# A change to a kernel

A Trainium2 kernel in raw Bass. Each change is traced through the code before it is run; then its result is given, and at the end why.

## The inputs

From the reference program:

~~~python
D_MODEL = 1024
BATCH = 1
SEQ = 256
DEPTH = 2
N_MIXERS = 4
N_PER_MIXER = tuple((DEPTH - m + N_MIXERS - 1) // N_MIXERS for m in range(N_MIXERS))
PLE_DIM = 256
ROPE_THETA = 10000.0
EPS = 1e-6
Q_BLOCK = 128
D_FF = (-((-8 * D_MODEL) // 3) + 255) // 256 * 256
GLA_HEADS = 4
GLA_DK = D_MODEL // 2
GLA_DV = D_MODEL
GLA_HK = GLA_DK // GLA_HEADS
GLA_HV = GLA_DV // GLA_HEADS
GLA_RANK = 16
GLA_TAU = 16.0
GLA_CHUNK = 64
GLA_IN = 2 * GLA_DK + 2 * GLA_DV + 2 * GLA_RANK
DIFF_HEAD_DIM = 64
DIFF_HEADS = D_MODEL // (2 * DIFF_HEAD_DIM)
DIFF_IN = 3 * D_MODEL
SSD_D_INNER = 2 * D_MODEL
SSD_HEAD_DIM = 64
SSD_HEADS = SSD_D_INNER // SSD_HEAD_DIM
SSD_GROUPS = 8
SSD_STATE = 128
SSD_CONV = 5
SSD_CHUNK = 128
SSD_CONV_DIM = SSD_D_INNER + 2 * SSD_GROUPS * SSD_STATE
SSD_IN = SSD_D_INNER + SSD_CONV_DIM + 2 * SSD_HEADS
DIL_PAIRS = ((128, 1), (512, 4), (2048, 16))
DIL_GROUPS = len(DIL_PAIRS)
DIL_HEADS = 16
DIL_HEAD_DIM = 64
DIL_WIDTH = DIL_HEADS * DIL_HEAD_DIM
def setup_inputs(seed=0):
    out = dict(first_inputs(seed))
    for name, value in second_inputs(seed + 1).items():
        if name != "x":
            out[name + "_2"] = value
    return out
def setup_inputs(seed=0):
    import zlib
    import numpy as np
    out = dict(_drawn_inputs(seed))
    spreads = {}
    factors = {'ple_norm': 4.369,
     'gla_b_gate_f': 8.0,
     'gla_b_gate_b': 8.0,
     'diff_lam_q1': 4.683,
     'diff_lam_k1': 6.922,
     'diff_lam_q2': 3.745,
     'diff_lam_k2': 6.36,
     'norm_g_2': 4.069,
     'q_norm_g_2': 8.0,
     'k_norm_g_2': 8.0}
    for name, (base, spread) in spreads.items():
        noise = np.random.default_rng([zlib.crc32(name.encode()), seed]).standard_normal(out[name].shape)
        drawn = base * np.exp(spread * noise) if base else spread * noise
        out[name] = jnp.asarray(drawn.astype(out[name].dtype))
    for name, factor in factors.items():
        out[name] = (out[name] * factor).astype(out[name].dtype)
    return out
~~~

## The kernel

This version passes the check below. Parts that the changes do not touch are left out, as marked.

~~~python
import math
from contextlib import ExitStack
import numpy as np
import concourse.bass as bass
from concourse import mybir
from concourse.alu_op_type import AluOpType as ALU
F32 = mybir.dt.float32
F32R = mybir.dt.float32r
U32 = mybir.dt.uint32
ACT = mybir.ActivationFunctionType
AXX = mybir.AxisListType.X
P = 128
SEQ, D = 256, 1024
TT = SEQ // P
KT = D // P
NW = 512
EPS = 1e-6
FF = (-((-8 * D) // 3) + 255) // 256 * 256
FKT = FF // P
FT = FF // 256
PLE = 256
HALF = D // 2
GLA_H, GLA_HK, GLA_HV, GLA_C, GLA_R = 4, 128, 256, 64, 16
GLA_K = GLA_H * GLA_HK
DF_H, DF_HD = 8, 64
# ... lines 26 to 46 stand in the diff
    END.append(END[-1] + _n)
# ... lines 48 to 53 stand in the diff
T_BANKS = (4, 5, 6, 7)
class Count:
    def __init__(self, sem):
        self.sem, self.value, self.turn, self.rate = sem, {}, None, {}
    def up(self, name, by=1):
        self.value[name] = self.value.get(name, 0) + by
        return self.value[name]
    def wait(self, eng, name, value):
        if self.turn is not None:
            eng.wait_ge(self.sem(name), self.turn * self.rate[name] + value)
        elif value > 0:
            eng.wait_ge(self.sem(name), value)
    def enter(self, turn, rate):
        self.turn, self.rate, self.before = turn, rate, dict(self.value)
    def leave(self, turns):
        for name, value in self.value.items():
            step = value - self.before.get(name, 0)
# ... lines 71 to 73 left out
def build(nc, stream, x, p, cols_d, rows_d, consts_d, wgate_d, out):
    ctx = ExitStack()
    with ctx:
        def sb(name, shape, dt=F32, scope=ctx):
            return scope.enter_context(nc.sbuf_tensor(name, shape, dt))
        sems = {}
        def sem(name):
            if name not in sems:
                sems[name] = ctx.enter_context(nc.semaphore(name))
            return sems[name]
        bank = [ctx.enter_context(nc.psum_tensor(f"bank{b}", [P, NW], F32)) for b in range(8)]
# ... lines 85 to 88 left out
        X = (sb("x_hi", [P, KT, SEQ], F32R), sb("x_lo", [P, KT, SEQ], F32R))
        Y = (sb("y_hi", [P, KT, SEQ], F32R), sb("y_lo", [P, KT, SEQ], F32R))
# ... lines 91 to 101 left out
        ident = consts[:, K_ID:K_ID + P]
# ... lines 103 to 107 left out
        qkT = sb("gla_qkT", [P, 2, GLA_H * SEQ], scope=s)
# ... lines 109 to 136 left out
        dtok = sb("df_tok", [P, 2, TT, NW], scope=s)
        dsq = sb("df_sq", [P, TT, NW], scope=s)
# ... lines 139 to 143 left out
        dss = sb("df_ss", [P, 3, TT * 8], scope=s)
# ... lines 145 to 157 left out
        mtok = sb("mb_tok", [P, 2, TT, NW], scope=s)
        msq = sb("mb_sq", [P, TT, NW], scope=s)
        mT = sb("mb_qkT", [P, 2, KT, SEQ], scope=s)
        mv = sb("mb_v", [P, TT, D], scope=s)
        mz = sb("mb_z", [P, TT, D], scope=s)
        mgain = sb("mb_gain", [P, 2], scope=s)
        mss = sb("mb_ss", [P, 3, TT * 8], scope=s)
# ... lines 165 to 175 stand in the diff
        @block.sync
        def _(sp):
            sp.dma_start(h[:, :, :], x.rearrange("(t p) d -> p t d", p=P)).then_inc(sem("x_in"), 16)
            sp.dma_start(consts[:, :], consts_d).then_inc(sem("consts_in"), 16)
            sp.dma_start(cols[:, :], cols_d).then_inc(sem("cols_in"), 16)
# ... lines 181 to 184 left out
            sp.dma_start(rows[:, :], rows_d.to_broadcast([P, N_ROWS])).then_inc(sem("rows_in"), 16)
# ... lines 186 to 192 left out
            for half in range(2):
                sp.wait_ge(sem("h_new"), 28 + 2 * (half + 1))
                sp.dma_start(out.rearrange("(t p) d -> p t d", p=P)[:, :, half * HALF:(half + 1) * HALF],
                             h[:, :, half * HALF:(half + 1) * HALF]).then_inc(sem("out_done"), 16)
            sp.wait_ge(sem("out_done"), 32)
        @block.gpsimd
        def _(pool):
            c = Count(sem)
            def power(src, mean, dst, n, scale, gain=None):
                nc.gpsimd.tensor_scalar(mean, src, scale, EPS, ALU.mult, ALU.add).then_inc(sem("pool_step"), 1)
                c.wait(pool, "pool_step", c.up("pool_step"))
                last = nc.gpsimd.tensor_tensor(dst, mean, neg_half[:, 0:n], ALU.pow)
                if gain is not None:
                    last.then_inc(sem("pool_step"), 1)
                    c.wait(pool, "pool_step", c.up("pool_step"))
                    last = nc.gpsimd.tensor_scalar(dst, dst, gain, None, ALU.mult)
                return last
            def row_norm(j):
# ... lines 211 to 213 left out
                c.wait(pool, "pool_step", c.up("pool_step"))
                power(ms[:, j, 0, :], ms[:, j, 1, :], rstd[:, j, :], TT, 1.0 / D).then_inc(sem("rstd"), 1)
            nc.gpsimd.memset(neg_half[:, :], -0.5).then_inc(sem("pool_step"), 1)
            c.wait(pool, "pool_step", c.up("pool_step"))
# ... lines 218 to 225 left out
            for t in range(4):
                pool.wait_ge(sem("df_ss"), TT * (t + 1))
                power(dss[:, 0, :], dss[:, 1, :], dss[:, 2, :], TT * 8, 1.0 / DF_HD).then_inc(sem("df_rstd"), 1)
# ... lines 229 to 235 left out
                pool.wait_ge(sem("mb_ss"), TT * (t + 1))
                power(mss[:, 0, :], mss[:, 1, :], mss[:, 2, :], TT * 8, 1.0 / MB_HD).then_inc(sem("mb_rstd"), 1)
        @block.scalar
        def _(act):
            c = Count(sem)
            pos = [0]
            A = nc.scalar.activation
            def split_to(end):
                for u in range(pos[0], min(end, UNITS)):
                    c.wait(act, f"raw{u % RAW}", 16 * (u // RAW + 1))
                    if u >= RING:
                        c.wait(act, "w_used", u - RING + 1)
                    w = 256 if u == 0 else 2 * NW
                    A(whi[:, u % RING, 0:w], raw[:, u % RAW, 0:w], ACT.Copy).then_inc(sem("w_hi"), 1)
                pos[0] = max(pos[0], min(end, UNITS))
            def lhs_hi(dst, gain, banks):
                for b in banks:
                    c.wait(act, "lhs_filled", c.up("lhs_filled"))
                    kt = 2 * (b - T_BANKS[0])
                    for k in range(2):
                        scale = 1.0 if gain is None else gain(kt + k)
                        last = A(dst[0][:, kt + k, :], bank[b][:, k * SEQ:(k + 1) * SEQ], ACT.Copy, scale=scale)
                    last.then_inc(sem("lhs_hi"), 1)
# ... lines 259 to 262 left out
                    act.wait_ge(sem("h_new"), 4 * (j - 1) + 2 * (half + 1))
# ... lines 264 to 268 left out
            def next_lhs(j, dst, tile):
                first = tile + 1
# ... lines 271 to 276 left out
            def evacuate(tile, j, dst, width, signal, func=ACT.Copy, scale=None):
                split_to(END[tile + 1] + AHEAD)
                act.wait_ge(sem("rstd"), j + 1)
                c.wait(act, "w_used", END[tile + 1])
                for t in range(TT):
                    A(dst(t), bank[2 * (tile % 2) + t][:, 0:width], func,
                      scale=(scale if scale is not None else rstd[:, j, :])[:, t:t + 1]).then_inc(sem(signal), 1)
# ... lines 284 to 328 left out
            def ffn(n, src):
# ... lines 330 to 332 left out
                def tile(t):
                    split_to(END[t + 1] + AHEAD)
                    c.wait(act, "w_used", END[t + 1])
                    for k in range(TT):
                        A(sg[:, (t - tin) % 2, k, :], bank[2 * (t % 2) + k][:, 0:256], ACT.Silu,
                          scale=rstd[:, j, k:k + 1]).then_inc(sem("ffn_silu"), 1)
# ... lines 339 to 380 left out
            for t in range(6):
                dst = (lambda k, t=t: dtok[:, t % 2, k, :]) if t < 4 else \
# ... lines 383 to 395 left out
                if t < 4:
                    if t:
                        act.wait_ge(sem("df_ss"), TT * t)
                    act.wait_ge(sem("df_in"), TT * (t + 1))
                    for k in range(TT):
                        A(dsq[:, k, :], dtok[:, t % 2, k, :], ACT.Square).then_inc(sem("df_sq"), 1)
            def df_exp(hd):
# ... lines 403 to 405 left out
                for m in range(2):
                    for q in range(TT):
                        A(dp[:, hd % 2, m, q, :], bank[T_BANKS[2 * (hd % 2) + m]][:, q * SEQ:(q + 1) * SEQ], ACT.Exp,
                          scale=DF_HD ** -0.5, bias=dstat[:, hd % 2, 4 + 2 * m + q:5 + 2 * m + q],
                          accum_out=dstat[:, hd % 2, 8 + 2 * m + q:9 + 2 * m + q]).then_inc(sem("df_exp"), 1)
            def df_copy(hd):
# ... lines 412 to 414 left out
                A(daT[:, hd % 2, :], bank[hd % 2][:, :], ACT.Copy).then_inc(sem("df_aT"), 1)
            act.wait_ge(sem("df_lam"), 2)
            A(lam[:, 2:4], lam[:, 0:2], ACT.Exp).then_inc(sem("df_lamexp"), 1)
            df_exp(0)
            for hd in range(DF_H):
# ... lines 420 to 422 left out
                if hd % 4 == 3:
                    act.wait_ge(sem("df_av"), hd + 1)
                    g = hd // 4
                    for q in range(TT):
                        A(do[:, q, g * NW:(g + 1) * NW], bank[2 + q][:, :], ACT.Copy).then_inc(sem("df_o"), 1)
            for g in range(2):
# ... lines 429 to 432 left out
                for q in range(TT):
                    A(dsq[:, q, :], do[:, q, g * NW:(g + 1) * NW], ACT.Square).then_inc(sem("df_osq"), 1)
            lhs_hi(X, lambda kt: cols[:, C_DF:C_DF + 1], T_BANKS)
            ffn(1, Y)
            def conv_tile(t):
                split_to(END[t + 1] + AHEAD)
                c.wait(act, "w_used", END[t + 1])
                for k in range(TT):
                    A(cact[:, (t - CV_IN) % 2, k, 0, :], bank[2 * (t % 2) + k][:, 2 * P:3 * P], ACT.Copy,
                      scale=rstd[:, 6, k:k + 1])
                    A(cact[:, (t - CV_IN) % 2, k, 1, :], bank[2 * (t % 2) + k][:, 3 * P:4 * P], ACT.Silu,
                      scale=rstd[:, 6, k:k + 1]).then_inc(sem("cv_act"), 1)
# ... lines 445 to 448 left out
            with act.Fori(0, 2) as i:
                c.enter(i, {"w_used": 8, "w_hi": 8, "cv_act": 4, **{f"raw{r}": 32 for r in range(RAW)}})
                conv_tile(CV_IN + 3)
                conv_tile(CV_IN + 4)
                c.leave(2)
# ... lines 454 to 501 stand in the diff
            c = Count(sem)
            pos = [0]
            V = nc.vector
            def split_to(end):
                for u in range(pos[0], min(end, UNITS)):
                    c.wait(dve, "w_hi", u + 1)
                    w = 256 if u == 0 else 2 * NW
                    V.tensor_tensor(wlo[:, u % RING, 0:w], raw[:, u % RAW, 0:w],
                                    whi[:, u % RING, 0:w].bitcast(F32), ALU.subtract).then_inc(sem("w_lo"), 1)
                pos[0] = max(pos[0], min(end, UNITS))
            def lhs_lo(dst, gain, banks):
                for b in banks:
                    c.wait(dve, "lhs_hi", c.up("lhs_hi"))
                    kt = 2 * (b - T_BANKS[0])
                    if gain is None:
                        V.tensor_tensor(dst[1][:, kt:kt + 2, :], bank[b][:, :].rearrange("p (k s) -> p k s", k=2),
                                        dst[0][:, kt:kt + 2, :].bitcast(F32), ALU.subtract)\
                            .then_inc(sem("lhs"), 1)
                        continue
                    for k in range(2):
                        last = V.scalar_tensor_tensor(dst[1][:, kt + k, :], bank[b][:, k * SEQ:(k + 1) * SEQ],
                                                      gain(kt + k), dst[0][:, kt + k, :].bitcast(F32),
                                                      ALU.mult, ALU.subtract)
                    last.then_inc(sem("lhs"), 1)
            def norm_gain(j):
                return lambda kt: cols[:, C_NORM + j * KT + kt:C_NORM + j * KT + kt + 1]
            def residual(tile, half):
                split_to(END[tile + 1] + AHEAD - 2)
                c.wait(dve, "w_used", END[tile + 1])
                for t in range(TT):
                    V.tensor_tensor(h[:, t, half * HALF:(half + 1) * HALF], h[:, t, half * HALF:(half + 1) * HALF],
                                    bank[2 * (tile % 2) + t][:, :], ALU.add).then_inc(sem("h_new"), 1)
# ... lines 534 to 553 left out
            for d in range(2):
                dve.wait_ge(sem("gla_exp"), 4 * (d + 1))
                V.tensor_tensor(qE[:, d, :], qkT[:, 0, :], grown[:, 0, :], ALU.mult).then_inc(sem("gla_gated"), 1)
# ... lines 557 to 578 left out
            for hd in range(GLA_H):
# ... lines 580 to 582 left out
                base = 6 * hd
# ... lines 584 to 612 left out
            def ffn(n, src):
                tin, tout, tple = layer(n)
                j = 3 * n + 1
                def product(t):
                    split_to(END[t + 1] + AHEAD)
                    for k in range(TT):
                        c.wait(dve, "ffn_silu", c.up("ffn_silu"))
                        V.scalar_tensor_tensor(mid[:, (t - tin) % 2, k, :], bank[2 * (t % 2) + k][:, 256:512],
                                               rstd[:, j, k:k + 1], sg[:, (t - tin) % 2, k, :],
                                               ALU.mult, ALU.mult).then_inc(sem("ffn_mid"), 1)
                def parts(t, kt, at):
                    b = T_BANKS[(t - tin) % 2]
                    src_ap = bank[b][:, :].rearrange("p (k s) -> p k s", k=2)
                    split_to(at + AHEAD)
                    c.wait(dve, "ffn_T_filled", c.up("ffn_T_filled"))
                    V.tensor_scalar(M[0][:, bass.ds(kt, 2), :], src_ap, 1.0, None, ALU.mult)\
                        .then_inc(sem("ffn_hi"), 1)
                    c.wait(dve, "ffn_hi", c.up("ffn_hi"))
                    V.tensor_tensor(M[1][:, bass.ds(kt, 2), :], src_ap, M[0][:, bass.ds(kt, 2), :].bitcast(F32),
                                    ALU.subtract).then_inc(sem("ffn_lhs"), 1)
# ... lines 633 to 651 left out
                V.tensor_tensor(PT[1][:, :, :], bank[6][:, :].rearrange("p (k s) -> p k s", k=2),
                                PT[0][:, :, :].bitcast(F32), ALU.subtract).then_inc(sem("pT"), 1)
                j += 1
                mixer_out(tout, j, src)
                for half in range(2):
                    t = tple + 2 * half
                    split_to(END[t + 2] + AHEAD - 2)
                    dve.wait_ge(sem("ple_sig"), TT * (2 * n + half + 1))
                    c.wait(dve, "w_used", END[t + 2])
# ... lines 661 to 663 left out
                    for k in range(TT):
                        dve.wait_ge(sem("ple_gated"), TT * (2 * n + half) + k + 1)
                        V.tensor_tensor(h[:, k, half * HALF:(half + 1) * HALF], h[:, k, half * HALF:(half + 1) * HALF],
                                        gated[:, k, :], ALU.add).then_inc(sem("h_new"), 1)
# ... lines 668 to 674 left out
            for w in range(2):
                for m in range(2):
                    g = rows[:, (R_GQ, R_GK)[w] + m * DF_HD:(R_GQ, R_GK)[w] + (m + 1) * DF_HD]
                    lo, hi = m * DF_HD, (m + 1) * DF_HD
                    V.tensor_tensor(rot[:, w, 0, :, lo:hi], cos, g.unsqueeze(1).to_broadcast([P, TT, DF_HD]), ALU.mult)
                    V.tensor_tensor(rot[:, w, 1, :, lo:lo + HD2], sin[:, :, 0:HD2],
                                    g[:, HD2:DF_HD].unsqueeze(1).to_broadcast([P, TT, HD2]), ALU.mult)
                    V.tensor_tensor(rot[:, w, 1, :, lo + HD2:hi], sin[:, :, HD2:DF_HD],
                                    g[:, 0:HD2].unsqueeze(1).to_broadcast([P, TT, HD2]), ALU.mult)\
                        .then_inc(sem("df_rot"), 1)
            lrow = rows[:, R_LAM:R_LAM + 4 * DF_HD].rearrange("p (a b e) -> p a b e", a=2, b=2)
            V.tensor_tensor(do[:, 0, 0:2 * DF_HD].rearrange("p (a e) -> p a e", a=2),
                            lrow[:, :, 0, :], lrow[:, :, 1, :], ALU.mult).then_inc(sem("df_lam"), 1)
# ... lines 688 to 699 stand in the diff
                    V.tensor_tensor(x3, x3, ss[:, 2, k * 8:(k + 1) * 8].unsqueeze(2).to_broadcast([P, 8, NW // 8]),
                                    ALU.mult).then_inc(sem(signal), 1)
# ... lines 702 to 708 stand in the diff
                    x4 = xt.rearrange("p (a u e) -> p a u e", a=8, u=2)
                    m4 = dm2[:, k, :].rearrange("p (a u e) -> p a u e", a=8, u=2)
                    sn = rot[:, w, 1, k, :].rearrange("p (m u e) -> p m u e", m=2, u=2)
                    dve.wait_ge(sem("df_unit"), TT * t + k + 1)
                    for u in range(2):
                        for m in range(2):
                            last = V.tensor_tensor(m4[:, m:8:2, u, :], x4[:, m:8:2, 1 - u, :],
                                                   sn[:, m, u, :].unsqueeze(1).to_broadcast([P, 4, HD2]), ALU.mult)
# ... lines 717 to 731 left out
            def df_max(hd):
# ... lines 733 to 741 left out
                V.tensor_scalar(stt[:, 4:8], stt[:, 0:4], -DF_HD ** -0.5, None, ALU.mult).then_inc(sem("df_max"), 1)
            def df_a(hd):
                stt = dstat[:, hd % 2, :]
                dve.wait_ge(sem("df_exp"), 4 * (hd + 1))
                V.reciprocal(stt[:, 12:16], stt[:, 8:12]).then_inc(sem("df_recip"), 1)
                dve.wait_ge(sem("df_recip"), 2 * hd + 1)
                V.tensor_scalar(stt[:, 0:2], stt[:, 14:16], lam[:, 5:6], None, ALU.mult).then_inc(sem("df_recip"), 1)
# ... lines 749 to 754 left out
                for q in range(TT):
                    dve.wait_ge(sem("df_p1"), TT * hd + q + 1)
                    V.scalar_tensor_tensor(da[:, hd % 2, q, :], dp[:, hd % 2, 0, q, :], stt[:, 12 + q:13 + q],
                                           dp[:, hd % 2, 1, q, :], ALU.mult, ALU.add).then_inc(sem("df_a"), 1)
# ... lines 759 to 763 left out
            for g in range(2):
                dve.wait_ge(sem("df_osq"), TT * (g + 1))
                for q in range(TT):
                    V.tensor_reduce(dss[:, 0, q * 4:(q + 1) * 4], dsq[:, q, :].rearrange("p (a e) -> p a e", a=4),
                                    AXX, ALU.add).then_inc(sem("df_oss"), 1)
                dve.wait_ge(sem("df_orstd"), g + 1)
                for q in range(TT):
                    o3 = do[:, q, g * NW:(g + 1) * NW].rearrange("p (a e) -> p a e", a=4)
                    V.tensor_tensor(o3, o3, dss[:, 2, q * 4:(q + 1) * 4].unsqueeze(2).to_broadcast([P, 4, P]),
                                    ALU.mult).then_inc(sem("df_y"), 1)
# ... lines 774 to 777 left out
            def conv_product(t):
                split_to(END[t + 1] + AHEAD)
                for k in range(TT):
                    c.wait(dve, "cv_act", c.up("cv_act"))
# ... lines 782 to 786 left out
            def conv_parts(t, blk, at):
# ... lines 788 to 790 left out
                c.wait(dve, "cv_T_filled", c.up("cv_T_filled"))
                def tap(k):
                    return cols[:, bass.ds(blk * CONV_K + (C_CONV + k), 1)]
                def step(ins):
                    ins.then_inc(sem("cv_step"), 1)
                    c.wait(dve, "cv_step", c.up("cv_step"))
# ... lines 797 to 804 left out
                V.tensor_tensor(Y[1][:, bass.ds(blk, 1), :], cc[:, 3, :].unsqueeze(1),
                                Y[0][:, bass.ds(blk, 1), :].bitcast(F32), ALU.subtract).then_inc(sem("cv_lhs"), 1)
# ... lines 807 to 817 left out
                c.leave(2)
            pos[0] += 8
            conv_parts(CV_IN + 6, 6, END[CV_IN + 7] + 2)
            conv_product(CV_IN + 7)
            conv_parts(CV_IN + 7, 7, END[CV_OUT] + 2)
# ... lines 823 to 839 stand in the diff
                V.tensor_reduce(mstat[:, hd % 2, 1:2], ms2[:, hd % 2, P:3 * P], AXX, ALU.max)\
                    .then_inc(sem("mb_rowmax"), 1)
# ... lines 842 to 870 stand in the diff
            T = nc.tensor
            free = {}
# ... lines 873 to 886 stand in the diff
                        c.wait(pe, *need[k])
                    u = END[tile] + k
                    c.wait(pe, "w_lo", u + 1)
                    each = 2 if width == NW else KT
                    for t in range(TT):
                        for kk in range(each):
                            kt = kt0 + 2 * k + kk
                            for i, (a, w) in enumerate(((0, whi), (0, wlo), (1, whi))):
# ... lines 895 to 902 stand in the diff
                        free[pair + t] = (signal, c.up(signal, by))
            def lhs_T(src, banks):
                need = []
                for b in banks:
                    claim(b)
                    for k in range(2):
                        for t in range(TT):
                            kt = 2 * (b - T_BANKS[0]) + k
                            last = T.transpose(bank[b][:, k * SEQ + t * P:k * SEQ + (t + 1) * P],
                                               src[:, t, kt * P:(kt + 1) * P], ident)
                    last.then_inc(sem("lhs_filled"), 1)
                    free[b] = ("lhs", c.up("lhs"))
                    need.append(free[b])
                return need
# ... lines 917 to 922 stand in the diff
                product(tile + 1, lhs, signal, hooks=[(2, lambda: got.extend(h_T(0, version)))])
                return got
            pe.wait_ge(sem("consts_in"), 16)
            pe.wait_ge(sem("x_in"), 16)
            need = lhs_T(h, T_BANKS)
            def z_T():
                pe.wait_ge(sem("gla_in"), 2)
                claim(4)
# ... lines 931 to 978 left out
            def gla_scores():
                for g in range(4):
                    d, t = divmod(g, 2)
                    claim(T_BANKS[g])
                    for hd in range(GLA_H):
                        at = slice(hd * SEQ + t * P, hd * SEQ + (t + 1) * P)
# ... lines 985 to 993 left out
            def gla_u(hd):
                plan = ((4, 0, 0, 0), (4, 1, 0, 2), (5, 0, 1, 2), (6, 0, 0, 1), (6, 1, 1, 1), (7, 0, 1, 3))
# ... lines 996 to 1006 left out
            def gla_o(hd):
# ... lines 1008 to 1010 left out
                at = slice((hd % 2) * GLA_HV, (hd % 2 + 1) * GLA_HV)
# ... lines 1012 to 1038 left out
            need = lhs_T(gr, T_BANKS)
            got = []
# ... lines 1041 to 1047 left out
            def ffn(n, src, got):
# ... lines 1049 to 1085 left out
                half0 = []
                need = [("ffn_lhs", FT * n + k + 1) for k in range(FT)]
# ... lines 1088 to 1099 left out
            half = ffn(0, X, got)
# ... lines 1101 to 1159 left out
            need = lhs_T(do, T_BANKS)
            got = chained(DF_OUT, X, "h_new", 4, need=need)
            half = ffn(1, Y, got)
            def cv_T(t):
                b = T_BANKS[(t - CV_IN) % 2]
                c.wait(pe, "cv_prod", TT * (t - CV_IN + 1))
# ... lines 1166 to 1176 left out
            for t in (CV_IN + 1, CV_IN + 2):
                product(t, X, "cv_prod", hooks=[(2, lambda t=t: cv_T(t - 1))])
            with pe.Fori(0, 2) as i:
                c.enter(i, {"w_lo": 8, "w_used": 8, "cv_prod": 4, "cv_lhs": 2})
                for t in (CV_IN + 3, CV_IN + 4):
                    product(t, X, "cv_prod", hooks=[(2, lambda t=t: cv_T(t - 1))])
                c.leave(2)
            for b, (name, value) in list(free.items()):
                free[b] = (name, value + {"cv_prod": 4, "cv_lhs": 2}.get(name, 0))
# ... lines 1186 to 1211 stand in the diff
                T.matmul(bank[b][:, P:3 * P], mT[r, 0, blk, P:SEQ], mT[r, 1, blk, :], start=True, stop=True)\
                    .then_inc(sem("mb_scores"), 1)
# ... lines 1214 to 1260 stand in the diff
            for j in range(0, size, of)]
def _constants():
    i = np.arange(P)
    same = (i[:, None] // GLA_C) == (i[None, :] // GLA_C)
    up = same & (i[:, None] <= i[None, :])
    down = same & (i[:, None] >= i[None, :])
    strict = same & (i[:, None] > i[None, :])
    half = DF_HD // 2
# ... lines 1269 to 1277 left out
def kernel(**inputs):
# ... lines 1279 to 1283 left out
    first = np.zeros((1, P, 2 * NW), np.float32)
    first[0, :, :z.shape[1]] = z
    def layer(n):
        gate, proj = _units(a["ple_w_gate"][n], _plain(D)), _units(a["ple_w_proj"][n], _plain(D))
        return [_units(a["ffn_w_in"][n], _grouped(2 * FF, 2, 256)), _units(a["ffn_w_out"][n], _plain(D)),
                gate[:KT // 2], proj[:1], gate[KT // 2:], proj[1:]]
    stream = np.concatenate(
# ... lines 1291 to 1297 stand in the diff
        [g.reshape(-1, P).T for g in norms + [a["gla_g_out"][0], a["diff_g_sub"][0]]]
        + [np.concatenate([a[g][0]] * 2)[:, None] for g in ("q_norm_g_2", "k_norm_g_2")]
        + [a["conv_w_2"][0].reshape(CONV_K, KT, P).transpose(2, 1, 0).reshape(P, -1)], 1)
    rows = np.concatenate([a["diff_g_q"][0].ravel(), a["diff_g_k"][0].ravel()]
                          + [a[f"diff_lam_{n}"][0] for n in ("q1", "k1", "q2", "k2")])[None]
    wgate = np.zeros((33, 2 * GLA_K), np.float32)
# ... lines 1304 to 1315 left out
~~~

## The check

Each version is built for the chip and then run in the instruction-level simulator with its race detector on. The run must end, and the outputs must be finite and agree with the reference within bounds. A version can fail by a data race, a semaphore race, a deadlock, NaN or inf, wrong values, a read of memory that it has not written, or a refusal by the build. The simulator fills memory that was never written with NaN and refuses most reads of bytes that still belong to an earlier tile.

## Change 1, to the kernel above

~~~diff
--- before.py
+++ after.py
@@ -26,21 +26,23 @@
 LAMBDA_INIT = 0.8 - 0.6 * math.exp(-0.3)
 MB_H, MB_HD = 16, 64
 CONV_K = 3
-TILES = [1] + [KT // 2] * 6 + [KT // 2] * 2 + [KT // 2] * FT + [FKT // 2] * 2 + [KT // 2, 1] * 2
+IN, OUT = KT // 2, [KT // 4] * 4
+LAYER = [IN] * FT + [FKT // 2] * 2 + [IN, 1] * 2
+TILES = [1] + [IN] * 6 + [IN] * 2 + LAYER
 GLA_IN, GLA_OUT, FFN_IN0 = 0, 7, 9
 FFN_OUT0 = FFN_IN0 + FT
 PLE0 = FFN_OUT0 + 2
 DF_IN = PLE0 + 4
-TILES += [KT // 2] * 8 + [KT // 2] * FT + [FKT // 2] * 2 + [KT // 2, 1] * 2
+TILES += [IN] * 6 + [IN] * 2 + LAYER
 DF_OUT = DF_IN + 6
 FFN_IN1 = DF_OUT + 2
 FFN_OUT1 = FFN_IN1 + FT
 PLE1 = FFN_OUT1 + 2
 CV_IN = PLE1 + 4
-TILES += [KT // 2] * 10
+TILES += [IN] * 8 + [IN] * 2
 CV_OUT = CV_IN + 8
 MB_IN = CV_OUT + 2
-TILES += [KT // 2] * 10
+TILES += [IN] * 8 + OUT
 MB_OUT = MB_IN + 8
 END = [0]
 for _n in TILES:
@@ -48,6 +50,21 @@
 UNITS = END[-1]
 RAW, RING = 4, 8
 AHEAD = 6
+def plan(first, tiles, steps):
+    base = END[first]
+    found = [(base + u, 1, n, step, arg) for u, row in steps.items() for n, (step, arg) in enumerate(row)]
+    found += [(END[first + t + 1], 0, 0, "tile", t) for t in range(tiles)]
+    return [(u, step, arg) for u, _, _, step, arg in sorted(found, key=lambda x: x[:3])]
+_steps = {4: [("unit", 0)], 6: [("qkT", 0)], 8: [("unit", 1)], 10: [("qkT", 1)],
+          1: [("second", 0)], 16: [("unit", 2)], 18: [("qkT", 2)], 20: [("unit", 3)], 22: [("qkT", 3)]}
+for _h in range(MB_H):
+    _u = 11 + _h if _h < 8 else 15 + _h
+    for _step, _lag in (("scores", 0), ("pT", 2), ("av", 3)):
+        _steps.setdefault(_u + _lag, []).append((_step, _h))
+for _u, _step in ((29, ("z", 0)), (31, ("half", 0)), (34, ("z", 1)), (35, ("half", 1))):
+    _steps.setdefault(_u, []).append(_step)
+MB_PLAN = plan(MB_IN, 8, _steps)
+MB_QK = (0, 1, 3, 4)
 C_NORM, C_GLA, C_DF, C_QG, C_KG, C_CONV, N_COLS = 0, 64, 66, 67, 68, 69, 69 + KT * CONV_K
 K_ID, K_TRI, K_MASK, K_COS, K_SIN, K_DIST, N_CONST = 0, 128, 384, 640, 768, 896, 896 + 384
 R_GQ, R_GK, R_LAM, N_ROWS = 0, 128, 256, 512
@@ -165,11 +182,11 @@
         mstat = sb("mb_stat", [P, 2, 4], scope=s)
         msum = sb("mb_sum", [P, TT, MB_H], scope=s)
         mrec = sb("mb_rec", [P, TT, MB_H], scope=s)
-        mo = sb("mb_o", [P, TT, NW], scope=s)
+        mo = sb("mb_o", [P, TT, D], scope=s)
+        ms2 = sb("mb_s", [P, 2, 3 * P], scope=s)
+        mp = sb("mb_p", [P, 3, 3 * P], scope=s)
         mpT = sb("mb_pT", [P, 2, 3 * P], scope=s)
         s.close()
-        ms2 = mtok[:, :, :, :].rearrange("p a t n -> p (a t) n")
-        mp = ms2
         block = ctx.enter_context(nc.Block())
         def layer(n):
             return (FFN_IN0, FFN_OUT0, PLE0) if n == 0 else (FFN_IN1, FFN_OUT1, PLE1)
@@ -454,48 +471,54 @@
             pos[0] += 8
             conv_tile(CV_IN + 7)
             next_lhs(7, X, CV_OUT)
-            for t in range(8):
-                split_to(END[MB_IN + t] + 1 + AHEAD)
-                if 2 <= t < 6:
-                    which = (t - 2) // 2
-                    for b in range(2):
-                        g = 2 * (t - 2) + b
-                        act.wait_ge(sem("mb_T_filled"), g + 1)
-                        if g == 0:
-                            act.wait_ge(sem("mb_gain"), 1)
-                        blk = 4 * ((t - 2) % 2) + 2 * b
-                        A(mT[:, which, blk:blk + 2, :],
-                          bank[T_BANKS[g % 4]][:, :].rearrange("p (a s) -> p a s", a=2), ACT.Copy,
-                          scale=mgain[:, which:which + 1]).then_inc(sem("mb_T"), 1)
-                func = ACT.Silu if t >= 6 else ACT.Copy
-                dst = (lambda k, t=t: mtok[:, t % 2, k, :]) if t < 4 else \
-                    (lambda k, t=t: (mv if t < 6 else mz)[:, k, (t % 2) * NW:(t % 2 + 1) * NW])
-                evacuate(MB_IN + t, 7, dst, NW, "mb_in", func=func)
-                if t < 4:
-                    if t:
-                        act.wait_ge(sem("mb_ss"), TT * t)
+            def mb_tile(t):
+                m = MB_QK.index(t) if t in MB_QK else None
+                if m is not None:
+                    if m >= 2:
+                        act.wait_ge(sem("mb_T_filled"), 2 * (m - 1))
+                    evacuate(MB_IN + t, 7, lambda k: mtok[:, m % 2, k, :], NW, "mb_in")
+                    if m:
+                        act.wait_ge(sem("mb_ss"), TT * m)
                     act.wait_ge(sem("mb_in"), TT * (t + 1))
                     for k in range(TT):
-                        A(msq[:, k, :], mtok[:, t % 2, k, :], ACT.Square).then_inc(sem("mb_sq"), 1)
+                        A(msq[:, k, :], mtok[:, m % 2, k, :], ACT.Square).then_inc(sem("mb_sq"), 1)
+                elif t < 6:
+                    evacuate(MB_IN + t, 7, lambda k: mv[:, k, t // 3 * NW:(t // 3 + 1) * NW], NW, "mb_in")
+                else:
+                    evacuate(MB_IN + t, 7, lambda k: mz[:, k, (t - 6) * NW:(t - 5) * NW], NW, "mb_in",
+                             func=ACT.Silu)
+            def mb_qkT(m):
+                for b in range(2):
+                    act.wait_ge(sem("mb_T_filled"), 2 * m + b + 1)
+                    blk = 4 * (m // 2) + 2 * b
+                    A(mT[:, m % 2, blk:blk + 2, :], bank[4 + b][:, :].rearrange("p (a s) -> p a s", a=2),
+                      ACT.Copy, scale=mgain[:, m % 2:m % 2 + 1]).then_inc(sem("mb_T"), 1)
             def mb_exp(hd):
                 act.wait_ge(sem("mb_max"), hd + 1)
-                if hd >= 2:
-                    act.wait_ge(sem("mb_pT_filled"), hd - 1)
+                if hd >= 3:
+                    act.wait_ge(sem("mb_pT_filled"), hd - 2)
                 for q in range(TT):
                     lo, hi = (0, P) if q == 0 else (P, 3 * P)
-                    A(mp[:, 2 + hd % 2, lo:hi], ms2[:, hd % 2, lo:hi], ACT.Exp, bias=mstat[:, hd % 2, 2 + q:3 + q],
+                    A(mp[:, hd % 3, lo:hi], ms2[:, hd % 2, lo:hi], ACT.Exp, bias=mstat[:, hd % 2, 2 + q:3 + q],
                       accum_out=msum[:, q, hd:hd + 1]).then_inc(sem("mb_exp"), 1)
             def mb_copy(hd):
                 act.wait_ge(sem("mb_pT_filled"), hd + 1)
                 if hd >= 2:
                     act.wait_ge(sem("mb_av"), hd - 1)
-                A(mpT[:, hd % 2, :], bank[hd % 2][:, 0:3 * P], ACT.Copy).then_inc(sem("mb_pT"), 1)
-            mb_exp(0)
-            for hd in range(MB_H):
-                if hd + 1 < MB_H:
-                    mb_exp(hd + 1)
-                mb_copy(hd)
-            lhs_hi(Y, None, T_BANKS)
+                A(mpT[:, hd % 2, :], bank[6][:, 0:3 * P], ACT.Copy).then_inc(sem("mb_pT"), 1)
+            act.wait_ge(sem("mb_gain"), 1)
+            for u, step, arg in MB_PLAN:
+                split_to(u + AHEAD)
+                if step == "tile":
+                    mb_tile(arg)
+                elif step == "qkT":
+                    mb_qkT(arg)
+                elif step == "scores":
+                    mb_exp(arg)
+                elif step == "pT":
+                    mb_copy(arg)
+                elif step == "half":
+                    lhs_hi(Y, None, (4, 5) if arg == 0 else (6, 7))
             split_to(UNITS)
         @block.vector
         def _(dve):
@@ -688,12 +711,12 @@
             dve.wait_ge(sem("df_lam"), 1)
             V.tensor_reduce(lam[:, 0:2], do[:, 0, 0:2 * DF_HD].rearrange("p (a e) -> p a e", a=2), AXX, ALU.add)\
                 .then_inc(sem("df_lam"), 1)
-            def head_norm(base, t, tok, sq, ss, sig_sq, sig_ss, sig_rstd, signal):
+            def head_norm(at, t, tok, sq, ss, sig_sq, sig_ss, sig_rstd, signal):
                 c.wait(dve, sig_sq, TT * (t + 1))
                 for k in range(TT):
                     V.tensor_reduce(ss[:, 0, k * 8:(k + 1) * 8], sq[:, k, :].rearrange("p (a e) -> p a e", a=8),
                                     AXX, ALU.add).then_inc(sem(sig_ss), 1)
-                split_to(END[base + t + 1] + AHEAD + 1)
+                split_to(at + AHEAD + 1)
                 dve.wait_ge(sem(sig_rstd), t + 1)
                 for k in range(TT):
                     x3 = tok[:, t % 2, k, :].rearrange("p (a e) -> p a e", a=8)
@@ -702,7 +725,7 @@
             dve.wait_ge(sem("df_rot"), 4)
             for t in range(4):
                 split_to(END[DF_IN + t + 1] + AHEAD)
-                head_norm(DF_IN, t, dtok, dsq, dss, "df_sq", "df_ss", "df_rstd", "df_unit")
+                head_norm(END[DF_IN + t + 1], t, dtok, dsq, dss, "df_sq", "df_ss", "df_rstd", "df_unit")
                 w = t // 2
                 for k in range(TT):
                     xt = dtok[:, t % 2, k, :]
@@ -823,17 +846,13 @@
             mixer_out(CV_OUT, 7, X)
             V.tensor_scalar(mgain[:, 0:1], cols[:, C_QG:C_QG + 1], MB_HD ** -0.5, None, ALU.mult)
             V.tensor_copy(mgain[:, 1:2], cols[:, C_KG:C_KG + 1]).then_inc(sem("mb_gain"), 1)
-            for t in range(4):
-                split_to(END[MB_IN + t + 1] + AHEAD)
-                head_norm(MB_IN, t, mtok, msq, mss, "mb_sq", "mb_ss", "mb_rstd", "mb_unit")
-            split_to(END[MB_IN + 8] + AHEAD - 2)
             def mb_max(hd):
                 slope = 2.0 ** (-8.0 * (hd + 1) / MB_H)
                 dve.wait_ge(sem("mb_scores"), hd + 1)
                 if hd >= 2:
                     dve.wait_ge(sem("mb_exp"), TT * (hd - 1))
                 V.scalar_tensor_tensor(ms2[:, hd % 2, 0:3 * P], consts[:, K_DIST:K_DIST + 3 * P], slope,
-                                       bank[T_BANKS[hd % 4]][:, 0:3 * P], ALU.mult, ALU.add)\
+                                       bank[4 + hd % 2][:, 0:3 * P], ALU.mult, ALU.add)\
                     .then_inc(sem("mb_biased"), 1)
                 dve.wait_ge(sem("mb_biased"), hd + 1)
                 V.tensor_reduce(mstat[:, hd % 2, 0:1], ms2[:, hd % 2, 0:P], AXX, ALU.max)
@@ -842,29 +861,36 @@
                 dve.wait_ge(sem("mb_rowmax"), hd + 1)
                 V.tensor_scalar(mstat[:, hd % 2, 2:4], mstat[:, hd % 2, 0:2], -1.0, None, ALU.mult)\
                     .then_inc(sem("mb_max"), 1)
-            def mb_out(g):
-                dve.wait_ge(sem("mb_exp"), TT * 8 * (g + 1))
-                V.reciprocal(mrec[:, :, 8 * g:8 * g + 8], msum[:, :, 8 * g:8 * g + 8]).then_inc(sem("mb_recip"), 1)
+            def mb_o(hd):
+                g = hd // 4
+                dve.wait_ge(sem("mb_exp"), TT * (hd + 1))
+                V.reciprocal(mrec[:, :, 4 * g:4 * g + 4], msum[:, :, 4 * g:4 * g + 4]).then_inc(sem("mb_recip"), 1)
                 dve.wait_ge(sem("mb_recip"), g + 1)
-                dve.wait_ge(sem("mb_av"), 8 * (g + 1))
-                for q in range(TT):
-                    V.tensor_tensor(mo[:, q, :].rearrange("p (a e) -> p a e", a=8),
-                                    bank[2 + q][:, :].rearrange("p (a e) -> p a e", a=8),
-                                    mrec[:, q, 8 * g:8 * g + 8].unsqueeze(2).to_broadcast([P, 8, MB_HD]), ALU.mult)\
-                        .then_inc(sem("mb_o"), 1)
-                for q in range(TT):
-                    dve.wait_ge(sem("mb_o"), TT * g + q + 1)
-                    V.tensor_tensor(mz[:, q, g * NW:(g + 1) * NW], mz[:, q, g * NW:(g + 1) * NW], mo[:, q, :],
-                                    ALU.mult).then_inc(sem("mb_y"), 1)
-            for hd in range(MB_H):
-                mb_max(hd)
-                if hd == 10:
-                    mb_out(0)
-            mb_out(1)
-            lhs_lo(Y, None, T_BANKS)
-            residual(MB_OUT, 0)
+                dve.wait_ge(sem("mb_av"), hd + 1)
+                V.tensor_tensor(mo[:, :, g * SEQ:(g + 1) * SEQ].rearrange("p q (a e) -> p q a e", a=4),
+                                bank[7][:, :].rearrange("p (q a e) -> p q a e", q=TT, a=4),
+                                mrec[:, :, 4 * g:4 * g + 4].unsqueeze(3).to_broadcast([P, TT, 4, MB_HD]), ALU.mult)\
+                    .then_inc(sem("mb_o"), 1)
+            def mb_y(g):
+                dve.wait_ge(sem("mb_o"), 2 * (g + 1))
+                dve.wait_ge(sem("mb_in"), TT * (7 + g))
+                V.tensor_tensor(mz[:, :, g * NW:(g + 1) * NW], mz[:, :, g * NW:(g + 1) * NW],
+                                mo[:, :, g * NW:(g + 1) * NW], ALU.mult).then_inc(sem("mb_y"), 1)
+            for u, step, arg in MB_PLAN:
+                split_to(u + AHEAD)
+                if step == "unit":
+                    head_norm(u, arg, mtok, msq, mss, "mb_sq", "mb_ss", "mb_rstd", "mb_unit")
+                elif step == "scores":
+                    mb_max(arg)
+                elif step == "av" and arg % 4 == 3:
+                    mb_o(arg)
+                elif step == "z":
+                    mb_y(arg)
+                elif step == "half":
+                    lhs_lo(Y, None, (4, 5) if arg == 0 else (6, 7))
             split_to(UNITS)
-            residual(MB_OUT + 1, 1)
+            residual(MB_OUT + 2, 0)
+            residual(MB_OUT + 3, 1)
         @block.tensor
         def _(pe):
             c = Count(sem)
@@ -873,14 +899,16 @@
             def claim(b):
                 if b in free:
                     c.wait(pe, *free[b])
-            def product(tile, lhs, signal, kt0=0, need=None, hooks=(), width=NW, by=1):
+            def product(tile, lhs, signal, kt0=0, need=None, hooks=(), width=NW, by=1, beside=None, part=None):
                 pair = 2 * (tile % 2)
                 hooks = dict(hooks)
                 n = TILES[tile]
                 for k in range(n):
+                    if beside is not None:
+                        beside(END[tile] + k)
                     if k in hooks:
                         hooks[k]()
-                    if k == 0:
+                    if k == 0 and part != 1:
                         claim(pair)
                         claim(pair + 1)
                     if need is not None and need[k] is not None:
@@ -895,8 +923,8 @@
                                 last = T.matmul(bank[pair + t][:, 0:width],
                                                 lhs[a][:, kt, t * P:(t + 1) * P],
                                                 w[:, u % RING, kk * width:(kk + 1) * width],
-                                                start=k == kk == i == 0,
-                                                stop=k == n - 1 and kk == each - 1 and i == 2)
+                                                start=part != 1 and k == kk == i == 0,
+                                                stop=part != 0 and k == n - 1 and kk == each - 1 and i == 2)
                     last.then_inc(sem("w_used"), 1)
                 if signal is not None:
                     for t in range(TT):
@@ -917,6 +945,11 @@
             def h_T(half, version):
                 pe.wait_ge(sem("h_new"), 4 * (version - 1) + 2 * (half + 1))
                 return lhs_T(h, (4, 5) if half == 0 else (6, 7))
+            def parts(tile, lhs, need, beside):
+                for part in range(2):
+                    for t in range(2):
+                        product(tile + 2 * part + t, lhs, "h_new" if part else None, kt0=4 * part, part=part,
+                                need=need[2 * part:] if t == 0 else None, beside=beside)
             def chained(tile, lhs, signal, version, need=None, hooks=()):
                 got = []
                 product(tile, lhs, signal, need=need, hooks=hooks)
@@ -1186,26 +1219,20 @@
             product(CV_IN + 7, X, "cv_prod", hooks=[(2, lambda: cv_T(CV_IN + 6))])
             got = chained(CV_OUT, Y, "h_new", 7, need=[("cv_lhs", 2 * (k + 1)) for k in range(4)],
                           hooks=[(2, lambda: cv_T(CV_IN + 7))])
-            def mb_T(t):
-                pe.wait_ge(sem("mb_unit"), TT * (t + 1))
+            def mb_T(m):
+                pe.wait_ge(sem("mb_unit"), TT * (m + 1))
                 for b in range(2):
-                    g = 2 * t + b
-                    claim(T_BANKS[g % 4])
+                    claim(4 + b)
                     for k in range(2):
                         for tt in range(TT):
-                            last = T.transpose(bank[T_BANKS[g % 4]][:, k * SEQ + tt * P:k * SEQ + (tt + 1) * P],
-                                               mtok[:, t % 2, tt, (2 * b + k) * P:(2 * b + k + 1) * P], ident)
+                            last = T.transpose(bank[4 + b][:, k * SEQ + tt * P:k * SEQ + (tt + 1) * P],
+                                               mtok[:, m % 2, tt, (2 * b + k) * P:(2 * b + k + 1) * P], ident)
                     last.then_inc(sem("mb_T_filled"), 1)
-                    free[T_BANKS[g % 4]] = ("mb_T", g + 1)
-            more4 = list(got) + [None, None]
-            def mb_second():
-                more4[2:4] = h_T(1, 7)
-            product(MB_IN, X, "mb_in", need=more4, hooks=[(1, mb_second)])
-            product(MB_IN + 1, X, "mb_in")
-            for t in range(2, 8):
-                product(MB_IN + t, X, "mb_in", hooks=[(1, lambda t=t: mb_T(t - 2))] if t < 6 else ())
+                    free[4 + b] = ("mb_T", 2 * m + b + 1)
             def mb_scores(hd):
-                b = T_BANKS[hd % 4]
+                b = 4 + hd % 2
+                if hd % 8 == 0:
+                    pe.wait_ge(sem("mb_T"), 4 * (hd // 8 + 1))
                 claim(b)
                 r, blk = slice((hd % 2) * MB_HD, (hd % 2 + 1) * MB_HD), hd // 2
                 T.matmul(bank[b][:, 0:P], mT[r, 0, blk, 0:P], mT[r, 1, blk, 0:P], start=True, stop=True)
@@ -1214,47 +1241,58 @@
                 free[b] = ("mb_biased", hd + 1)
             def mb_pT(hd):
                 pe.wait_ge(sem("mb_exp"), TT * (hd + 1))
-                claim(hd % 2)
+                claim(6)
                 for n in range(3):
-                    last = T.transpose(bank[hd % 2][:, n * P:(n + 1) * P], mp[:, 2 + hd % 2, n * P:(n + 1) * P], ident)
+                    last = T.transpose(bank[6][:, n * P:(n + 1) * P], mp[:, hd % 3, n * P:(n + 1) * P], ident)
                 last.then_inc(sem("mb_pT_filled"), 1)
-                free[hd % 2] = ("mb_pT", hd + 1)
+                free[6] = ("mb_pT", hd + 1)
             def mb_av(hd):
+                if hd % 8 == 0:
+                    pe.wait_ge(sem("mb_in"), TT * (3 + 3 * (hd // 8)))
                 pe.wait_ge(sem("mb_pT"), hd + 1)
-                at = slice((hd % 8) * MB_HD, (hd % 8 + 1) * MB_HD)
-                if hd % 8 == 0:
-                    claim(2)
-                    claim(3)
-                T.matmul(bank[2][:, at], mpT[:, hd % 2, 0:P], mv[:, 0, hd * MB_HD:(hd + 1) * MB_HD],
+                if hd % 4 == 0:
+                    claim(7)
+                at = [slice(q * SEQ + (hd % 4) * MB_HD, q * SEQ + (hd % 4 + 1) * MB_HD) for q in range(TT)]
+                T.matmul(bank[7][:, at[0]], mpT[:, hd % 2, 0:P], mv[:, 0, hd * MB_HD:(hd + 1) * MB_HD],
                          start=True, stop=True)
                 for k in range(2):
-                    last = T.matmul(bank[3][:, at], mpT[:, hd % 2, (k + 1) * P:(k + 2) * P],
+                    last = T.matmul(bank[7][:, at[1]], mpT[:, hd % 2, (k + 1) * P:(k + 2) * P],
                                     mv[:, k, hd * MB_HD:(hd + 1) * MB_HD], start=k == 0, stop=k == 1)
                 last.then_inc(sem("mb_av"), 1)
-                if hd % 8 == 7:
-                    for q in range(TT):
-                        free[2 + q] = ("mb_o", TT * (hd // 8) + q + 1)
-            pe.wait_ge(sem("mb_T"), 8)
-            pe.wait_ge(sem("mb_in"), 16)
-            mb_scores(0)
-            mb_scores(1)
-            for hd in range(MB_H):
-                if hd + 2 < MB_H:
-                    mb_scores(hd + 2)
-                mb_pT(hd)
-                if hd:
-                    mb_av(hd - 1)
-            mb_av(MB_H - 1)
-            pe.wait_ge(sem("mb_y"), 4)
-            need = lhs_T(mz, T_BANKS)
-            product(MB_OUT, Y, "h_new", need=need)
-            product(MB_OUT + 1, Y, "h_new")
+                if hd % 4 == 3:
+                    free[7] = ("mb_o", hd // 4 + 1)
+            half0, halves = list(got) + [None, None], [None] * 4
+            def mb_beside(u):
+                for at, step, arg in MB_PLAN:
+                    if at != u:
+                        continue
+                    if step == "second":
+                        half0[2:4] = h_T(1, 7)
+                    elif step == "qkT":
+                        mb_T(arg)
+                    elif step == "scores":
+                        mb_scores(arg)
+                    elif step == "pT":
+                        mb_pT(arg)
+                    elif step == "av":
+                        mb_av(arg)
+                    elif step == "half":
+                        pe.wait_ge(sem("mb_y"), arg + 1)
+                        halves[2 * arg:2 * arg + 2] = lhs_T(mz, (4, 5) if arg == 0 else (6, 7))
+            product(MB_IN, X, "mb_in", need=half0, beside=mb_beside)
+            for t in range(1, 8):
+                product(MB_IN + t, X, "mb_in", beside=mb_beside)
+            parts(MB_OUT, Y, halves, mb_beside)
 def _units(w, tiles):
     k = w.shape[0]
     return np.concatenate([w[:, t].reshape(k // 256, 2, P, NW).transpose(0, 2, 1, 3).reshape(k // 256, P, 2 * NW)
                            for t in tiles])
 def _plain(n):
     return [slice(t, t + NW) for t in range(0, n, NW)]
+def _ordered(width, *tiles):
+    return [slice(t * width, (t + 1) * width) for t in tiles]
+def _parts(w):
+    return np.concatenate([_units(w[k:k + HALF], _plain(D)) for k in (0, HALF)])
 def _grouped(n, parts, of):
     size = n // parts
     return [np.concatenate([np.arange(q * size + j, q * size + j + of) for q in range(parts)])
@@ -1291,7 +1329,7 @@
         [first, _units(gla, _plain(3 * D)), _units(a["gla_w_out"][0], _plain(D))] + layer(0)
         + [_units(a["diff_w_in"][0], _plain(3 * D)), _units(a["diff_w_out"][0], _plain(D))] + layer(1)
         + [_units(a["conv_w_in_2"][0], _grouped(4 * D, 4, P)), _units(a["conv_w_out_2"][0], _plain(D)),
-           _units(a["attn_w_in_2"][0], _plain(4 * D)), _units(a["attn_w_out_2"][0], _plain(D))])
+           _units(a["attn_w_in_2"][0], _ordered(NW, 0, 2, 4, 1, 3, 5, 6, 7)), _parts(a["attn_w_out_2"][0])])
     norms = [a["norm_mix"][0], a["norm_ffn"][0], a["ple_norm"][0], a["norm_mix"][1], a["norm_ffn"][1],
              a["ple_norm"][1], a["norm_g_2"][0], a["norm_g_2"][1]]
     cols = np.concatenate(
~~~

### Trace

1. The hunks, in order:
   - Constants: the attention input is still 8 tiles of 4 units. The output becomes 4 tiles of 2 units. `MB_PLAN` and `MB_QK` are new.
   - Buffers: `mo` grows to D columns; `ms2` and `mp` become own tensors (2 and 3 slots).
   - Scalar: the tile loop and head loop become one walk of `MB_PLAN`, with waits on `mb_T_filled`, `mb_ss`, `mb_max`, `mb_pT_filled`, `mb_av`.
   - Vector: `head_norm` takes `at` instead of `base`. `mb_o` and `mb_y` replace `mb_out`, and the plan walk replaces the loops.
   - Tensor: `product` gains `beside` and `part`. Scores use banks 4/5, pT bank 6, av bank 7. `parts` does the output product.
   - Host: weight tiles are reordered 0,2,4,1,3,5,6,7, and the output weights are split by K half.

2. The plan, with B = `END[MB_IN]`. Tile t ends at B+4(t+1), and its entry sorts first at that unit. The units are `unit` 0..3 at 4, 8, 16, 20 and `qkT` at 6, 10, 18, 22. Head h<8 has scores at 11+h, pT at 13+h, av at 14+h. Head h≥8 has scores at 15+h, so the last is 30, 32, 33. Within one unit the order is list order. At 16 the dict literal already holds `("unit", 2)`. Then head 2 appends av, head 3 appends pT, head 5 appends scores. The order is tile 3, unit 2, av 2, pT 3, scores 5.

3. Does the weight order match the tiles? Tiles 0,1 are q0,k0, tile 2 is v0, tiles 3,4 are q1,k1, tile 5 is v1, tiles 6,7 are z. Columns 0,2,4,1,3,5,6,7 give exactly that. `mT[:, m % 2, 4*(m//2)+2b ...]` puts q in 0 and k in 1, and `mv` uses `t // 3` = 0 and 1 for t = 2 and 5. The mapping closes.

4. Is the split output product sound? Tiles MB_OUT and MB_OUT+2 share parity, hence a bank pair. Part 0 starts with `start=part != 1 and ...`, has kt 0..3 and no stop. Part 1 has kt 4..7 and adds. `need[2 * part:]` is copied at each call: halves 0,1 are filled at 31, halves 2,3 at 35, and the calls are at 32 and 36. `_parts` stacks rows 0..511 for both column tiles, then rows 512..1023. It agrees.

5. Can bank 7 lose sums? Each head's q1 pair of matmuls is adjacent. A new start clears bits and not data, which the Trainium skill's PSUM page states, so finished columns stay. The reuse at heads 4, 8, 12 waits on `mb_o`. `mb_o` reads after `mb_av` reaches hd+1. Closed.

6. Slot reuse: `mp` slot hd%3 is rewritten after `mb_pT_filled` hd-2, that is after head hd-3 was transposed. `mtok` slot m%2 is rewritten after `mb_T_filled` 2(m-1): m=2 waits for 2, m=3 for 4. Both hold.

7. Now the weight splitting, which all three engines share. In the Scalar walk `split_to(u + AHEAD)` runs before each step, so at u=B+16 units through index B+21 are issued. `evacuate` for tile 3 calls `split_to(END[tile + 1] + AHEAD)`, again B+22. Vector's walk does the same and has consumed through index B+21. But `head_norm(u, arg, ...)` then runs `split_to(at + AHEAD + 1)`, which is B+23. Its loop takes index B+22 and does `c.wait(dve, "w_hi", u + 1)`, a wait for B+23.

8. Who supplies that increment, and when? Only Scalar's `split_to`. The old Scalar loop began with `split_to(END[MB_IN + t] + 1 + AHEAD)` for the next tile, before any wait on later Vector work. The new loop reaches B+23 only at the first plan entry with u ≥ B+17.

9. Test the first trips. At u=B+4 Vector wants w_hi B+11. Scalar, after tile 0, has nothing for `unit` and goes to u=B+6, where `split_to` gives B+12 before `mb_qkT(0)`. At B+8 Vector wants B+15, and Scalar's next entry B+10 gives B+16. Neither blocks, because no Scalar step at the same unit needs Vector's later steps.

10. Test B+16. Scalar evacuates tile 3 (`mb_T_filled` ≥ 2 met, w_used B+16 from Tensor) and squares after `mb_ss` ≥ 4. It passes unit 2 and av 2, then does `mb_copy(3)`, whose `mb_pT_filled` ≥ 4 comes from Tensor at this same unit after `mb_exp` ≥ 8, already met. Next is scores 5: `mb_exp(5)` runs `act.wait_ge(sem("mb_max"), hd + 1)`, that is 6. `mb_max` 6 comes from Vector's `mb_max(5)`, which stands in Vector's order after `head_norm` for unit 2.

11. Could Vector pass by another way? `mb_sq` ≥ 6 is met and the reduces issue, but the split stands before the `mb_rstd` wait, and the engine's stream is in order. Index B+22 was not split before: at B+15 both stood at B+21. Nor is Tensor able to help, as it never increments `w_hi`. So Vector waits for `w_hi` = B+23 and Scalar for `mb_max` = 6, each supplied only behind the other's wait. The cycle does not depend on timing.

12. Would u=B+20 matter? `unit` 3 meets scores 9-free traffic there (head 8 starts at 23), with pT 7 and av 6; Scalar moves on to B+21. Only B+16 carries both a `unit` and a `scores`. No earlier race or bad read appeared in the printed steps. The forecast is a hang during the second input half, certain on every schedule, before any output is compared.

Verdict before the run: it deadlocks (chance of passing: 4 in 100).

### Result

The version deadlocked.

~~~text
DeadlockException: Deadlock detected!
simulate(): machine quiescent with 10 timeline(s) still parked — deadlock:
  Core 0: DVE waits for ACT, ACT waits for DVE.
  The program has branches, so an instruction said to be still to come may never run.
  Core 0: DVE is stuck at I-3382 (TensorTensor, kernel.py:532): w_hi (Sem127) is 279 and must be >= 280. ACT I-1639 (Activation, kernel.py:266) would add 1, but comes 4 instructions after I-1634, where ACT is stuck; 17 more instructions would add to it.
  Core 0: ACT is stuck at I-1634 (EventSemaphore, just before kernel.py:502): mb_max (Sem167) is 5 and must be >= 6. DVE I-3393 (TensorScalarPtr, kernel.py:862) would add 1, but comes 7 instructions after I-3382, where DVE is stuck; 10 more instructions would add to it.
  Core 0: PE is stuck at I-7753 (EventSemaphore, just before kernel.py:1228): mb_unit (Sem202) is 4 and must be >= 6. DVE I-3384 (TensorTensor, kernel.py:723) would add 1, but comes 1 instruction after I-3382, where DVE is stuck; 3 more instructions would add to it.
  Core 0: PL is stuck at I-213 (TensorScalarPtr, kernel.py:219): mb_ss (Sem123) is 6 and must be >= 8. DVE I-3422 (TensorReduce, kernel.py:717) would add 1, but comes 24 instru
~~~

## Trying a fix

Steps 7, 8, 10 and 11 found it. With `END[MB_IN]` = 257, their B+23 is the 280 that DVE wants of `w_hi`, at 279. ACT wants `mb_max` 6 for head 5, at 5. PE (`mb_unit` 6) and PL (`mb_ss` 8) only follow.

~~~diff
--- before.py
+++ after.py
@@ -880,5 +880,5 @@
                 split_to(u + AHEAD)
                 if step == "unit":
-                    head_norm(u, arg, mtok, msq, mss, "mb_sq", "mb_ss", "mb_rstd", "mb_unit")
+                    head_norm(u - 1, arg, mtok, msq, mss, "mb_sq", "mb_ss", "mb_rstd", "mb_unit")
                 elif step == "scores":
                     mb_max(arg)
~~~

With `u - 1` the split inside `head_norm` ends at `u + AHEAD`, which the walk has already reached, so Vector needs nothing that Scalar splits at a later unit. Tensor at unit u needs index u only, and plan entries lie at most three units apart, so it does not starve. Bank claims, slot reuse and the late output halves recount cleanly. What remains is a fault the hang hid: a race over newly placed buffers or a wrong value. Chance of passing: 87 in 100.

The patched version passed the check.

The run confirms the cause and that the one-line edit suffices in the simulator; the patched version was not run on a chip. The patch cures the fault, since Vector no longer waits for a split of a later plan unit. It gives up the one unit that Vector split before its `mb_rstd` wait, and keeps the plan walk whole. Scalar's walk could be mended instead, with `split_to(u + 1 + AHEAD)`; no run tried that.

## Why change 1 failed

The rule that decides comes from the code: each engine takes its stream in order, and here each of two increments lay behind the other engine's wait. Before the change, Scalar's tile loop opened with `split_to(END[MB_IN + t] + 1 + AHEAD)`, which covered the extra unit in `head_norm`, and the heads ran after all tiles. A chip would hang too: the Trainium skill's page on debugging hangs lists unsatisfiable semaphore waits as a cause.

The trace in hindsight. The forecast of the trace was right. Steps 7, 8, 10 and 11 decided it, and they hold. In the plan `unit` falls at 4, 8, 16, 20 and `scores` at 11 to 18 and 23 to 30, so only 16 is shared. The patched version settles the doubts of steps 3 to 6 for the simulator, since it keeps the weight order, the split output product, bank 7 and the slot waits.

To carry over. When several engines walk one shared plan and one of them prefetches further than the plan's own step, compare its highest awaited count with what the producer has issued by that step, and check whether any step that the producer takes before it issues the missing count, in the same unit or a later one, waits for something that engine gives only after its own wait.
